# A change to a kernel

A Trainium2 kernel in raw Bass. Each change is traced through the code before it is run; then its result is given, and at the end why.

## The inputs

From the reference program:

~~~python
D_MODEL = 1024
BATCH = 1
SEQ = 256
DEPTH = 2
CHUNK = 64
QBLOCK = 128
HEAD_DIM = 64
N_GROUPS = 4
GROUP_HEADS = D_MODEL // (N_GROUPS * HEAD_DIM)
GROUP_WIDTH = GROUP_HEADS * HEAD_DIM
D_MIX = N_GROUPS * GROUP_WIDTH
IDX_HEADS = 8
IDX_DIM = 32
TOPK_MAX = 256
T5_BUCKETS = 32
T5_MAX_DIST = 128
Q_LORA = 192
KV_LORA = 128
MLA_NOPE = HEAD_DIM
MLA_ROPE = HEAD_DIM // 2
MLA_V = HEAD_DIM
ROPE_THETA = 10000.0
LEFT_CHUNKS = 8
MAX_REL = 256
N_EXPERTS = 64
TOP_K = 8
D_EXPERT = D_MODEL // 4
D_SHARED = D_EXPERT
ROUTED_SCALE = 2.5
ALPHA = (2 * DEPTH) ** 0.25
BETA = (8 * DEPTH) ** -0.25
LN_EPS = 1e-5
RMS_EPS = 1e-6
IN_SIZES = (3 * GROUP_WIDTH, GROUP_HEADS, 3 * GROUP_WIDTH, IDX_HEADS * IDX_DIM, IDX_DIM, IDX_HEADS,
            Q_LORA, KV_LORA, MLA_ROPE, 3 * GROUP_WIDTH)
IN_SPLITS = tuple(int(v) for v in np.cumsum(IN_SIZES)[:-1])
D_IN = sum(IN_SIZES)
kernel_name = 'hybrid_fox_dsa_mla_chunkband_moe_deepnorm'
_drawn_inputs = setup_inputs
def setup_inputs(seed: int = 0) -> dict:
    key = jax.random.key(seed)
    ks = jax.random.split(key, 20)
    def nrm(k, shape, scale):
        return jax.random.normal(k, shape, jnp.float32) * scale
    return {
        'x': nrm(ks[0], (BATCH, SEQ, D_MODEL), 1.0),
        'w_in': nrm(ks[1], (DEPTH, D_MODEL, D_IN), D_MODEL ** -0.5),
        'b_forget': jax.random.uniform(ks[2], (DEPTH, GROUP_HEADS), jnp.float32, 1.0, 4.0),
        'mla_q_norm': 1.0 + nrm(ks[3], (DEPTH, Q_LORA), 0.02),
        'mla_kv_norm': 1.0 + nrm(ks[4], (DEPTH, KV_LORA), 0.02),
        'w_mla_uq': nrm(ks[5], (DEPTH, Q_LORA, GROUP_HEADS * (MLA_NOPE + MLA_ROPE)), Q_LORA ** -0.5),
        'w_mla_ukv': nrm(ks[6], (DEPTH, KV_LORA, GROUP_HEADS * (MLA_NOPE + MLA_V)), KV_LORA ** -0.5),
        't5_rel_bias': nrm(ks[7], (T5_BUCKETS, GROUP_HEADS), 0.5),
        'chunk_rel_bias': nrm(ks[8], (DEPTH, GROUP_HEADS, 2 * MAX_REL + 1), 0.5),
        'w_out': nrm(ks[9], (DEPTH, D_MIX, D_MODEL), BETA * D_MIX ** -0.5),
        'ln1_g': 1.0 + nrm(ks[10], (DEPTH, D_MODEL), 0.02),
        'ln1_b': nrm(ks[11], (DEPTH, D_MODEL), 0.02),
        'w_router': nrm(ks[12], (DEPTH, D_MODEL, N_EXPERTS), D_MODEL ** -0.5),
        'router_bias': nrm(ks[13], (DEPTH, N_EXPERTS), 0.01),
        'w_exp_gu': nrm(ks[14], (DEPTH, N_EXPERTS, D_MODEL, 2 * D_EXPERT), D_MODEL ** -0.5),
        'w_exp_down': nrm(ks[15], (DEPTH, N_EXPERTS, D_EXPERT, D_MODEL), BETA * D_EXPERT ** -0.5),
        'w_sh_gu': nrm(ks[16], (DEPTH, D_MODEL, 2 * D_SHARED), D_MODEL ** -0.5),
        'w_sh_down': nrm(ks[17], (DEPTH, D_SHARED, D_MODEL), BETA * D_SHARED ** -0.5),
        'ln2_g': 1.0 + nrm(ks[18], (DEPTH, D_MODEL), 0.02),
        'ln2_b': nrm(ks[19], (DEPTH, D_MODEL), 0.02),
    }
def setup_inputs(seed=0):
    import zlib
    import numpy as np
    out = dict(_drawn_inputs(seed))
    spreads = {}
    factors = {'mla_q_norm': 8.0, 'mla_kv_norm': 8.0}
    for name, (base, spread) in spreads.items():
        noise = np.random.default_rng([zlib.crc32(name.encode()), seed]).standard_normal(out[name].shape)
        drawn = base * np.exp(spread * noise) if base else spread * noise
        out[name] = __import__('jax').numpy.asarray(drawn.astype(out[name].dtype))
    for name, factor in factors.items():
        out[name] = (out[name] * factor).astype(out[name].dtype)
    return out
~~~

## The kernel

This version passes the check below. Parts that the changes do not touch are left out, as marked.

~~~python
from contextlib import ExitStack
import concourse.bass as bass
from concourse import mybir
# ... lines 4 to 9 stand in the diff
P = 128
BIG = -1e30
TAKEN = -3e38
# ... lines 13 to 16 left out
def build(nc, x, w_in, b_forget, mla_q_norm, mla_kv_norm, w_mla_uq, w_mla_ukv, t5_rel_bias,
          chunk_rel_bias, w_out, ln1_g, ln1_b, w_router, router_bias, w_exp_gu, w_exp_down,
          w_sh_gu, w_sh_down, ln2_g, ln2_b, rope_tab, t5_onehot, ones_row, out):
    _, SEQ, D = x.shape
    DEPTH = w_in.shape[0]
    NE, FF = w_exp_gu.shape[1], w_exp_down.shape[2]
    NT = SEQ // P
    KC = D // P
# ... lines 25 to 46 left out
    NIN = len(UNITS)
    NOUT = D // 256
    NPRE = NIN + NOUT
    RING = 6
    SLOT_F = KC * (256 + NH)
    TOPK = 8
    NIT = NE // 4
    HALF = P // 2
    U12 = 3 * 4
    SH = 3
    NEXT = NPRE + SH
    def slot(k):
        return (k + RING - (NPRE + 3) % RING) % RING
# ... lines 60 to 64 left out
    B0, B1, A0, C10, C20, A1, C11, C21, BD, AD, C1D, C2D = range(U12)
# ... lines 66 to 70 left out
    with ctx:
        at = [nc.sbuf_base + (-nc.sbuf_base) % 64]
        def sb(name, shape, dt=F32, where=None):
            cur = at if where is None else where
            size = 4
            for n in shape[1:]:
                size *= n
            t = nc.alloc_sbuf_tensor_at(name, shape, dt, offset=cur[0])
            cur[0] += size + (-size) % 32
            return t
        def sem(name):
            return ctx.enter_context(nc.semaphore(name))
        x_tok = sb("x_tok", [P, NT, D])
# ... lines 84 to 88 left out
        ident = sb("ident", [P, P])
        causal = sb("causal", [P, SEQ])
        block = sb("block", [P, SEQ])
        head_rows = sb("head_rows", [NH, NH, P])
# ... lines 93 to 99 stand in the diff
        number = sb("number", [NE, P])
        rank_at = sb("rank_at", [NE, NE])
# ... lines 102 to 124 left out
        order = sb("order", [1, NE], I32)
        square = sb("square", [P, QL])
        t5_w = sb("t5_w", [32, NH])
        raw_r = sb("raw_r", [P, RING, SLOT_F], F32R, where=list(at))
# ... lines 129 to 131 left out
        KB8 = UNIT_F * 4
# ... lines 133 to 140 stand in the diff
        at_b_hi = sb("at_b_hi", [P, FC, P], F32R, where=mo)
        at_b_lo = sb("at_b_lo", [P, FC, P], F32R, where=mo)
# ... lines 143 to 149 stand in the diff
        row_b = sb("row_b", [P, 2, SEQ], where=mo)
        row_c = sb("row_c", [P, 2, SEQ], where=mo)
# ... lines 152 to 157 stand in the diff
        count_t = sb("count_t", [NE, SEQ], where=mo)
        key_row = sb("key_row", [NE, NE], where=mo)
# ... lines 160 to 166 stand in the diff
        w2 = [shared_base + KC * 2 * FF * 4]
        w_hi_even = sb("w_hi_even", [P, KC * 256], F32R, where=list(w2))
        w_hi_late = sb("w_hi_late", [P, 2, KC * 256], F32R, where=[shared_base + 3 * KC * 2 * FF * 4])
        x_t = sb("x_t", [P, KC, SEQ], where=w2)
# ... lines 171 to 218 left out
        sw = setup_base
# ... lines 220 to 225 stand in the diff
        consts_loaded = sem("consts_loaded")
        pool_step = sem("pool_step")
        consts_built = sem("consts_built")
        t5_ps = sem("t5_ps")
        t5_sb = sem("t5_sb")
        t5_stored = sem("t5_stored")
        t5_loaded = sem("t5_loaded")
        raw_loaded = [sem(f"raw_loaded{s}") for s in range(RING)]
        params_loaded = sem("params_loaded")
        ln2_loaded = sem("ln2_loaded")
# ... lines 236 to 238 left out
        def layer_sem(name, n, start=0):
            s = sem(name)
            PER[s], START[s] = n, start
            return s
        split_done = layer_sem("split_done", SH + 6 * NIT)
        hi_done = layer_sem("hi_done", SH + 6 * NIT)
        unit_used = layer_sem("unit_used", SH + U12 * NIT, RING)
# ... lines 246 to 291 left out
        x_t_sb = layer_sem("x_t_sb", 1)
# ... lines 293 to 301 stand in the diff
        perm_ready = layer_sem("perm_ready", 1)
        order_ps = layer_sem("order_ps", 1)
        order_ready = layer_sem("order_ready", 1)
# ... lines 305 to 320 stand in the diff
        place_b_ready = layer_sem("place_b_ready", NIT)
        place_c_ready = layer_sem("place_c_ready", NIT)
# ... lines 323 to 342 left out
        def done(layer, s, k):
            return layer * PER[s] + k + START[s]
        def unit_loaded(layer, k, extra=0):
# ... lines 346 to 372 left out
        def piece_slot(s, piece, ring=raw):
            return ring[:, s, 0:UNIT_F].rearrange("p (c n) -> p c n", c=4 if piece < 2 else FC)
        def hi_slot(n, piece):
            return w_hi[n % 3][:].rearrange("p (c n) -> p c n", c=4 if piece < 2 else FC)
# ... lines 377 to 386 left out
        def _(sp):
# ... lines 388 to 390 left out
            with sp.Fori(0, DEPTH) as layer:
                sp.lower_ap_dma(w_in_unit(layer, 7))
                for k in range(NEXT):
# ... lines 394 to 398 left out
                    if k < RING:
                        sp.wait_ge(unit_used, done(layer, unit_used, slot(k) - RING + 1))
                    else:
                        read(sp, layer, k - RING)
                    if k < NIN:
                        n = UNITS[k][1]
                        sp.dma_start(in_slot(k, n), w_in_unit(layer, k)).then_inc(raw_loaded[slot(k)], 16)
                    elif k < NPRE:
                        c0 = 256 * (k - NIN)
                        sp.dma_start(in_slot(k, 256),
                                     w_out[layer, :, c0:c0 + 256].rearrange("(c p) n -> p c n", p=P))\
                            .then_inc(raw_loaded[slot(k)], 16)
                    else:
                        u = k - NPRE
                        sp.dma_start(piece_slot(slot(k), u), expert_sources(w_sh_gu[layer], w_sh_down[layer])[u])\
                            .then_inc(raw_loaded[slot(k)], 16)
                sp.wait_ge(x_mid, done(layer, x_mid, NT))
                sp.dma_start(ln_g[:], ln2_g[layer].partition_broadcast(P)).then_inc(ln2_loaded, 16)
                sp.dma_start(ln_b[:], ln2_b[layer].partition_broadcast(P)).then_inc(ln2_loaded, 16)
                def ranked_expert(it, c):
                    return sp.value_load(order[0:1, bass.ds(it * 4 + c, 1)], min_val=0, max_val=NE - 1)
                def load_piece(it, j, expert):
# ... lines 421 to 428 stand in the diff
                sp.wait_ge(order_ready, done(layer, order_ready, 1))
                sp.sem_inc(order_turn, 1)
                expert = {}
                for j in range(RING):
                    if CLASS[j] not in expert:
                        expert[CLASS[j]] = ranked_expert(0, CLASS[j])
                    if j < 3:
                        read(sp, layer, NEXT + j - RING)
                    else:
                        sp.wait_ge(unit_used, done(layer, unit_used, j - 2))
# ... lines 439 to 454 stand in the diff
                            expert[CLASS[j]] = ranked_expert(it + 1, CLASS[j])
# ... lines 456 to 467 stand in the diff
            sp.wait_ge(x_stored, 16 * NT)
        @prog.gpsimd
        def _(pool):
            pool.memset(ident[:], 0.0).then_inc(pool_step, 1)
            pool.memset(causal[:], 0.0).then_inc(pool_step, 1)
# ... lines 473 to 479 stand in the diff
                pool.iota(slot_col[HALF * h:HALF * (h + 1), 1:2], [[0, 1]], base=1, channel_multiplier=1,
                          allow_small_or_imprecise_dtypes=True)
            pool.drain()
            pool.iota(tie_row[:], [[-1, NE]], base=NE - 1, channel_multiplier=0, allow_small_or_imprecise_dtypes=True)
            pool.iota(tie_col[:], [[0, 1]], base=NE - 1, channel_multiplier=-1, allow_small_or_imprecise_dtypes=True)
            pool.iota(number[:], [[0, P]], base=0, channel_multiplier=1, allow_small_or_imprecise_dtypes=True)
            for c, (base, step) in enumerate(((0, 1), (NIT, 1), (2 * NIT, 2), (2 * NIT + 1, 2))):
                last = pool.iota(rank_at[:].rearrange("p (i c) -> p i c", c=4)[:, :, c], [[step, NIT]], base=base,
                                 channel_multiplier=0, allow_small_or_imprecise_dtypes=True)
            last.then_inc(consts_built, 1)
            pool.wait_ge(pool_step, 4)
            pool.affine_select(out=ident[:], in_=ident[:], compare_op=ALU.not_equal, fill=1.0, base=0,
                               pattern=[[-1, P]], channel_multiplier=1).then_inc(consts_built, 1)
            pool.affine_select(out=causal[:], in_=causal[:], compare_op=ALU.is_ge, fill=BIG, base=P,
                               pattern=[[-1, SEQ]], channel_multiplier=1).then_inc(consts_built, 1)
            pool.memset(block[0:CHUNK, SEQ - CHUNK:SEQ], BIG).then_inc(consts_built, 1)
            pool.affine_select(out=head_rows[:], in_=head_rows[:], compare_op=ALU.not_equal, fill=1.0, base=0,
                               pattern=[[-1, NH], [0, P]], channel_multiplier=1).then_inc(consts_built, 1)
            with pool.Fori(0, DEPTH) as layer:
                def split_lo(k, hi_ready=w_hi_ready, before=0):
                    for half in range(2):
                        full, hi, lo = half_of(k, half)
# ... lines 502 to 505 left out
                for i in range(STEPS):
                    if i < 2:
# ... lines 508 to 511 left out
                        pool.sem_inc(out_turn, 1)
# ... lines 513 to 520 left out
                    part = slice(2 * place, 2 * place + 2), slice(t * P, (t + 1) * P)
                    pool.wait_ge(pv_sb, done(layer, pv_sb, i + 1))
                    pool.tensor_tensor(x_lo[:, part[0], part[1]], mixed_t[:, part[0], part[1]], x_hi[:, part[0], part[1]],
# ... lines 524 to 535 stand in the diff
            nc.tensor.matmul(ps[0:NH, 7, 0:HANKEL], t5_w[:], t5_hot[:], start=True, stop=True).then_inc(t5_ps, 1)
# ... lines 537 to 539 left out
            def transpose_x(layer, bank, tile_ready, before, signal):
                for t in range(NT):
                    pe.wait_ge(tile_ready, done(layer, tile_ready, before + t))
                    for b in range(4):
# ... lines 544 to 546 left out
                        if t == NT - 1:
                            last.then_inc(signal, 1)
# ... lines 549 to 568 left out
            with pe.Fori(0, DEPTH) as layer:
# ... lines 570 to 704 left out
                def dense_gate_up(f, chunks, x_part, hi, lo, first, final):
                    o = ps[:, f // 2, SEQ * (f % 2):SEQ * (f % 2 + 1)]
                    for i, c in enumerate(chunks):
                        h, l = hi[:, i, f * P:(f + 1) * P], lo[:, i, f * P:(f + 1) * P]
                        nc.tensor.matmul(o, h, x_hi[:, c, :], start=(first and i == 0), stop=False, skip_group_check=True)
# ... lines 710 to 717 stand in the diff
                        last = dense_gate_up(f, range(4 * u, 4 * u + 4), u, hi_slot(u, u), piece_slot(slot(NPRE + u), u, raw_r),
                                             f % 2 == 0 and u == 0, u == 1)
                        if f == 2 * FC - 1:
                            last.then_inc(unit_used, 1)
                def dense_down(t, hi, lo):
                    for half in range(2):
                        for c in range(FC):
                            ah, al = a_hi[:, c, t * P:(t + 1) * P], a_lo[:, c, t * P:(t + 1) * P]
                            dh, dl = hi[:, c, half * 512:(half + 1) * 512], lo[:, c, half * 512:(half + 1) * 512]
                            for lhs, rhs in ((ah, dh), (al, dh), (ah, dl)):
# ... lines 728 to 740 stand in the diff
                            last = nc.tensor.matmul(ps[:, 4 + 2 * t + half, :], place[:, t * P:(t + 1) * P],
                                                    part[:, half * 512:(half + 1) * 512], start=False, stop=False,
# ... lines 743 to 761 left out
                shared_gate_up(2)
                pe.wait_ge(perm_ready, done(layer, perm_ready, 1))
                pe.wait_ge(mask_t_sb, done(layer, mask_t_sb, 1))
                nc.tensor.matmul(ps[:, 2, 0:NE], number[:], perm[:], start=True, stop=True).then_inc(order_ps, 1)
# ... lines 766 to 790 stand in the diff
                    for u, j in enumerate((B0, B1)):
                        pe.wait_ge(xb_lo_sb, done(layer, xb_lo_sb, it * 2 + (u + 1)))
                        pe.wait_ge(split_done, cast(layer, split_done, it, j))
                        hi, lo = weights(j)
# ... lines 795 to 799 left out
                        last.then_inc(unit_used, 1)
                    def dense_piece(u, j):
                        pe.wait_ge(split_done, cast(layer, split_done, it, j))
                        hi, lo = weights(j)
# ... lines 804 to 809 stand in the diff
                        last = nc.tensor.transpose(ps[:, 2, c * P:(c + 1) * P], a_b[:, c * P:(c + 1) * P], ident[:])
                    last.then_inc(b_t_ps, 1)
                    def pair_piece(u, pair):
                        for j in pair:
                            pe.wait_ge(*piece_loaded(layer, it, j))
                        for i in range(4):
                            c = 4 * u + i
                            for h, j in enumerate(pair):
                                last = nc.tensor.matmul(ps[HALF * h:HALF * (h + 1), 3, :], xc[:, c, HALF * h:HALF * (h + 1)],
                                                        piece_slot(j % RING, u)[:, i, :], start=(c == 0), stop=(c == KC - 1))
                                if i == 3:
                                    last.then_inc(unit_used, 1)
# ... lines 822 to 827 left out
                    hi, lo = weights(BD)
# ... lines 829 to 841 left out
                    last.then_inc(unit_used, 1)
# ... lines 843 to 850 left out
                    for half in range(2):
                        for c in range(FC):
                            for h, j in enumerate((C1D, C2D)):
                                last = nc.tensor.matmul(ps[HALF * h:HALF * (h + 1), 2 + half, :], at_c[:, c, HALF * h:HALF * (h + 1)],
                                                        piece_slot(j % RING, 2)[:, c, half * 512:(half + 1) * 512],
                                                        start=(c == 0), stop=(c == FC - 1))
                                if half == 1 and c == FC - 1:
                                    last.then_inc(unit_used, 1)
# ... lines 859 to 866 stand in the diff
                        last = scatter(place_c, t)
# ... lines 868 to 875 stand in the diff
        @prog.scalar
        def _(act):
# ... lines 878 to 880 left out
            nc.scalar.copy(t5_row[:], ps[0:NH, 7, 0:HANKEL]).then_inc(t5_sb, 1)
            act.wait_ge(t5_sb, 1)
            act.dma_start(t5_dram, t5_row[:]).then_inc(t5_stored, 16)
            with act.Fori(0, DEPTH) as layer:
                def split_pre(k, halves=range(2)):
                    s, n = unit_loaded(layer, k)
                    act.wait_ge(s, n)
                    for half in halves:
                        full, hi, _ = half_of(k, half)
                        nc.scalar.copy(hi, full).then_inc(w_hi_ready, 1)
                split_pre(0)
                for b in range(4):
                    act.wait_ge(xt_ps, done(layer, xt_ps, b + 1))
                    nc.scalar.copy(x_hi[:, 2 * b:2 * b + 2, :].rearrange("p c t -> p (c t)"), ps[:, b, :]).then_inc(xt_hi_sb, 1)
# ... lines 895 to 912 left out
                def bank(j):
# ... lines 914 to 984 left out
                for i in range(STEPS + 2):
                    if i < STEPS:
# ... lines 987 to 990 left out
                        for h in range(NH):
                            last = nc.scalar.activation(probs[:, i % 2, h, 0:P * (t + 1)], logits[:, i % 2, h, 0:P * (t + 1)],
                                                        ACT.Exp, bias=neg_max[:, i % 2, h:h + 1],
                                                        accum_out=row_sum[:, i % 2, h:h + 1])
# ... lines 995 to 1022 left out
                for b in range(4):
                    act.wait_ge(xt2_ps, done(layer, xt2_ps, b + 1))
                    nc.scalar.copy(x_hi[:, 2 * b:2 * b + 2, :].rearrange("p c t -> p (c t)"), ps[:, 4 + b, :]).then_inc(x_hi_sb, 1)
# ... lines 1026 to 1038 left out
                for t in range(NT):
                    last = nc.scalar.copy(by_expert[:, 0, t * P:(t + 1) * P], ps[t * NE:(t + 1) * NE, 3, SEQ:SEQ + P])
                last.then_inc(gates_t_sb, 1)
# ... lines 1042 to 1049 stand in the diff
                act.dma_start(ranked_dram, ranked[:]).then_inc(ranked_stored, 16)
# ... lines 1051 to 1066 stand in the diff
                    act.wait_ge(b_ready, done(layer, b_ready, it))
                    nc.scalar.activation(silu_b[:], ps[:, 2, 0:FF], ACT.Silu).then_inc(silu_b_done, 1)
                    high(it, A1)
                    act.wait_ge(b_t_ps, done(layer, b_t_ps, it + 1))
                    nc.scalar.copy(at_b_hi[:].rearrange("p c s -> p (c s)"), ps[:, 2, 0:FF]).then_inc(b_t_hi_sb, 1)
                    high(it, BD)
                    act.wait_ge(unit_used, used(layer, it, A1))
                    silu_dense(it + 1)
                    high(it, AD)
                    act.wait_ge(unit_used, used(layer, it, C21))
# ... lines 1077 to 1079 left out
                    nc.scalar.copy(o_hi[:, 0:512], ps[:, 0, :]).then_inc(b_out_hi_sb, 1)
                    act.wait_ge(unit_used, used(layer, it, BD))
                    nc.scalar.copy(o_hi[:, 512:D], ps[:, 1, :]).then_inc(b_out_hi_sb, 1)
                    act.wait_ge(c_t_ps, done(layer, c_t_ps, it + 1))
                    nc.scalar.copy(at_c[:].rearrange("p c s -> p (c s)"), ps[:, 2, 0:FF]).then_inc(c_t_sb, 1)
# ... lines 1085 to 1087 left out
                    act.wait_ge(c_half_ps, done(layer, c_half_ps, it + 1))
                    nc.scalar.copy(o_hi[:, 0:512], ps[:, 2, :]).then_inc(c_out_hi_sb, 1)
# ... lines 1090 to 1099 stand in the diff
                for t in range(NT):
                    act.wait_ge(var_ready, done(layer, var_ready, 4 + t))
                    nc.scalar.activation(rstd[:, t, :], rstd[:, t, :], ACT.Sqrt).then_inc(root_ready, 1)
        @prog.vector
        def _(dve):
            nc.vector.memset(zeros[:].bitcast(F32), 0.0)
            dve.wait_ge(consts_built, 6)
            def layer_norm(layer, t, base, signal, roots):
# ... lines 1108 to 1110 left out
                dve.drain()
                for half in range(2):
                    nc.vector.bn_stats(stats[:, t, half, :], x_tok[:, t, half * 512:(half + 1) * 512])
                dve.drain()
                nc.vector.bn_aggr(mean_var[:, t, :], stats[:, t, :, :])
                dve.drain()
# ... lines 1117 to 1124 left out
            with dve.Fori(0, DEPTH) as layer:
# ... lines 1126 to 1265 left out
                dve.drain()
                nc.vector.tensor_scalar(biased[:], biased[:], TAKEN, None, ALU.is_equal).then_inc(mask_ready, 1)
                dve.drain()
# ... lines 1269 to 1271 left out
                dve.drain()
                nc.vector.tensor_scalar(key_row[:], key_row[:], key_col[:], None, ALU.is_gt)
                dve.drain()
                nc.vector.tensor_reduce(rank[:], key_row[:], AX_X, ALU.add)
                dve.drain()
                nc.vector.tensor_scalar(perm[:], rank_at[:], rank[:], None, ALU.is_equal).then_inc(perm_ready, 1)
                nc.vector.tensor_tensor(scores[:], scores[:], biased[:], ALU.mult)
                dve.drain()
                nc.vector.tensor_reduce(gate_sum[:, :, 0], scores[:], AX_X, ALU.add)
                dve.drain()
                nc.vector.reciprocal(gate_sum[:], gate_sum[:])
                dve.drain()
                for t in range(NT):
# ... lines 1285 to 1330 stand in the diff
                    return nc.vector.scalar_tensor_tensor(picked[:, col, :], row[:, 1, :], slot_col[:, col:col + 1], row[:, 0, :],
                                                          ALU.is_equal, ALU.mult, accum_out=gate[:])
                def out_lo(ready, sb_done, it, bank):
                    for half in range(2):
                        part = slice(half * 512, (half + 1) * 512)
                        dve.wait_ge(ready, done(layer, ready, it * 2 + (half + 1)))
# ... lines 1337 to 1357 stand in the diff
                    nc.vector.tensor_tensor(gated[:], up, row_a[:].unsqueeze(1).to_broadcast([P, FC, SEQ]), ALU.mult)
                    dve.drain()
# ... lines 1360 to 1367 left out
                    if not final:
                        low(it + 1, B0)
# ... lines 1370 to 1378 stand in the diff
                dve.wait_ge(ln2_loaded, (layer + 1) * 32)
# ... lines 1380 to 1394 left out
def _t5_onehot(buckets, seq, width):
# ... lines 1396 to 1398 left out
    half = buckets // 2
# ... lines 1400 to 1424 left out
~~~

## The check

Each version is built for the chip and then run in the instruction-level simulator with its race detector on. The run must end, and the outputs must be finite and agree with the reference within bounds. A version can fail by a data race, a semaphore race, a deadlock, NaN or inf, wrong values, a read of memory that it has not written, or a refusal by the build. The simulator fills memory that was never written with NaN and refuses most reads of bytes that still belong to an earlier tile.

## Change 1, to the kernel above

~~~diff
--- before.py
+++ after.py
@@ -4,6 +4,7 @@
 F32 = mybir.dt.float32
 F32R = mybir.dt.float32r
 I32 = mybir.dt.int32
+U32 = mybir.dt.uint32
 ALU = mybir.AluOpType
 ACT = mybir.ActivationFunctionType
 AX_X = mybir.AxisListType.X
@@ -93,7 +94,7 @@
         rope_cs = sb("rope_cs", [P, NT, 2, RH])
         zeros = sb("zeros", [P, P], F32R)
         ones = sb("ones", [P, NE])
-        slot_row = sb("slot_row", [P, P])
+        token_row = sb("token_row", [P, SEQ])
         slot_col = sb("slot_col", [P, 2])
         tie_row = sb("tie_row", [NE, NE])
         tie_col = sb("tie_col", [NE, 1])
@@ -133,8 +134,8 @@
         shared_end = shared_base + 12 * KB8
         w_hi = [sb(f"w_hi{i}", [P, UNIT_F], F32R, where=[shared_base + o * KB8]) for i, o in enumerate((0, 1, 3))]
         mo = [shared_base + 4 * KB8]
-        xk_hi = sb("xk_hi", [P, NT, KC, P], F32R, where=mo)
-        xk_lo = sb("xk_lo", [P, NT, KC, P], F32R, where=mo)
+        xg_b = sb("xg_b", [P, D], where=mo)
+        xg_c = sb("xg_c", [P, D], where=mo)
         xb_hi = sb("xb_hi", [P, KC, P], F32R, where=mo)
         xb_lo = sb("xb_lo", [P, KC, P], F32R, where=mo)
         xc = sb("xc", [P, KC, P], where=mo)
@@ -143,7 +144,6 @@
         at_c = sb("at_c", [P, FC, P], where=mo)
         o_hi = sb("o_hi", [P, D], F32R, where=mo)
         o_lo = sb("o_lo", [P, D], F32R, where=mo)
-        hot = sb("hot", [P, NT, SEQ], F32R, where=mo)
         place_b = sb("place_b", [P, SEQ], F32R, where=mo)
         place_c = sb("place_c", [P, SEQ], F32R, where=mo)
         row_a = sb("row_a", [P, SEQ], where=mo)
@@ -152,6 +152,10 @@
         gate_b = sb("gate_b", [P, 1], where=mo)
         gate_c = sb("gate_c", [P, 1], where=mo)
         picked = sb("picked", [P, 2, SEQ], where=mo)
+        found = sb("found", [P, 2, SEQ], where=mo)
+        token = sb("token", [P, 2], where=mo)
+        token_b = sb("token_b", [P, 1], U32, where=mo)
+        token_c = sb("token_c", [P, 1], U32, where=mo)
         ranked = sb("ranked", [NE, 2, SEQ], where=mo)
         by_expert = sb("by_expert", [NE, 2, SEQ], where=mo)
         mask_t = sb("mask_t", [NE, SEQ], where=mo)
@@ -160,7 +164,6 @@
         key_col = sb("key_col", [NE, 1], where=mo)
         rank = sb("rank", [NE, 1], where=mo)
         perm = sb("perm", [NE, NE], where=mo)
-        pos_tok = sb("pos_tok", [P, NT, NE], where=mo)
         assert mo[0] <= shared_end, (mo[0], shared_end)
         assert shared_end <= nc.sbuf_usable_end, (shared_end, nc.sbuf_usable_end)
         w = [shared_base]
@@ -220,6 +223,7 @@
         t5_hot = sb("t5_hot", [32, HANKEL], where=sw)
         t5_row = sb("t5_row", [NH, HANKEL], where=sw)
         ps = ctx.enter_context(nc.psum_tensor("ps", [P, 8, 512], F32))
+        x_rows = nc.dram_tensor("x_by_token", (SEQ, D), F32, kind="Internal").ap()
         t5_dram = nc.dram_tensor("t5_by_distance", (NH, HANKEL), F32, kind="Internal").ap()
         ranked_dram = nc.dram_tensor("gates_by_rank", (NE, 2, SEQ), F32, kind="Internal").ap()
         x_loaded = sem("x_loaded")
@@ -293,9 +297,10 @@
         router_ps = layer_sem("router_ps", 1)
         scores_ready = layer_sem("scores_ready", 1)
         gates_ready = layer_sem("gates_ready", 1)
-        xk_turn = sem("xk_turn")
+        pool_turn = sem("pool_turn")
         order_turn = sem("order_turn")
-        xk_ready = layer_sem("xk_ready", 1)
+        rank_turn = sem("rank_turn")
+        x_rows_stored = layer_sem("x_rows_stored", 16 * NT)
         mask_ready = layer_sem("mask_ready", 1)
         count_ps = layer_sem("count_ps", 1)
         mask_t_sb = layer_sem("mask_t_sb", 1)
@@ -305,16 +310,19 @@
         gates_t_ps = layer_sem("gates_t_ps", 1)
         gates_t_sb = layer_sem("gates_t_sb", 1)
         pos_ready = layer_sem("pos_ready", 1)
-        pos_tok_ps = layer_sem("pos_tok_ps", 1)
         ranked_ps = layer_sem("ranked_ps", 1)
         ranked_sb = layer_sem("ranked_sb", 1)
         ranked_stored = layer_sem("ranked_stored", 16)
         row_a_loaded = layer_sem("row_a_loaded", 16 * NIT)
         row_b_loaded = layer_sem("row_b_loaded", 16 * NIT)
         row_c_loaded = layer_sem("row_c_loaded", 32 * NIT)
-        hot_ready = layer_sem("hot_ready", NIT)
-        gather_ps = layer_sem("gather_ps", 2 * NIT)
+        token_ready = layer_sem("token_ready", NIT)
+        xg_b_loaded = layer_sem("xg_b_loaded", 16 * NIT)
+        xg_c_loaded = layer_sem("xg_c_loaded", 16 * NIT)
+        xb_ps = layer_sem("xb_ps", NIT)
+        xc_ps = layer_sem("xc_ps", NIT)
         xb_hi_sb = layer_sem("xb_hi_sb", 2 * NIT)
+        xc_sb = layer_sem("xc_sb", NIT)
         xb_lo_sb = layer_sem("xb_lo_sb", 2 * NIT)
         silu_a_done = layer_sem("silu_a_done", 1 + NIT)
         a_ready = layer_sem("a_ready", 1 + NIT, 1)
@@ -421,8 +429,9 @@
                     e = expert[CLASS[j]]
                     sp.dma_start(piece_slot(j % RING, PIECE[j]), expert_sources(w_exp_gu[layer, e], w_exp_down[layer, e])[PIECE[j]])\
                         .then_inc(raw_loaded[j % RING], 16)
-                def load_rows(it):
+                def load_row_a(it):
                     sp.dma_start(row_a[:], ranked_dram[it * 4, 0].partition_broadcast(P)).then_inc(row_a_loaded, 16)
+                def load_rows_bc(it):
                     sp.dma_start(row_b[:], ranked_dram[it * 4 + 1].partition_broadcast(P)).then_inc(row_b_loaded, 16)
                     sp.dma_start(row_c[0:HALF], ranked_dram[it * 4 + 2].partition_broadcast(HALF)).then_inc(row_c_loaded, 16)
                     sp.dma_start(row_c[HALF:P], ranked_dram[it * 4 + 3].partition_broadcast(HALF)).then_inc(row_c_loaded, 16)
@@ -439,16 +448,21 @@
                     load_piece(0, j, expert)
                     if j == A0:
                         sp.wait_ge(ranked_stored, done(layer, ranked_stored, 16))
-                        load_rows(0)
-                def second_half(it):
+                        load_rows_bc(0)
+                        load_row_a(0)
+                def second_half(it, more):
                     expert = {}
                     for j in range(RING, U12):
                         if CLASS[j] not in expert:
                             expert[CLASS[j]] = ranked_expert(it, CLASS[j])
                         sp.wait_ge(unit_used, used(layer, it, j - RING))
                         load_piece(it, j, expert)
+                        if j == C11 and more:
+                            sp.wait_ge(place_c_ready, done(layer, place_c_ready, it + 1))
+                            sp.sem_inc(order_turn, 1)
+                            load_rows_bc(it + 1)
                 with sp.Fori(0, NIT - 1) as it:
-                    second_half(it)
+                    second_half(it, True)
                     expert = {}
                     for j in range(RING):
                         if CLASS[j] not in expert:
@@ -456,12 +470,10 @@
                         sp.wait_ge(unit_used, used(layer, it, j + RING))
                         load_piece(it + 1, j, expert)
                         if j == A0:
-                            sp.wait_ge(place_c_ready, done(layer, place_c_ready, it + 1))
-                            sp.sem_inc(order_turn, 1)
                             sp.wait_ge(a_ready, done(layer, a_ready, it + 2))
                             sp.sem_inc(order_turn, 1)
-                            load_rows(it + 1)
-                second_half(NIT - 1)
+                            load_row_a(it + 1)
+                second_half(NIT - 1, False)
             sp.wait_ge(x_next, done(DEPTH, x_next, 0))
             for t in range(NT):
                 sp.dma_start(out[0, t * P:(t + 1) * P, :], x_tok[:, t, :]).then_inc(x_stored, 16)
@@ -473,7 +485,7 @@
             pool.memset(block[:], 0.0).then_inc(pool_step, 1)
             pool.memset(head_rows[:], 0.0).then_inc(pool_step, 1)
             pool.memset(ones[:], 1.0).then_inc(consts_built, 1)
-            pool.iota(slot_row[:], [[1, P]], base=1, channel_multiplier=0, allow_small_or_imprecise_dtypes=True)
+            pool.iota(token_row[:], [[1, SEQ]], base=0, channel_multiplier=0, allow_small_or_imprecise_dtypes=True)
             pool.iota(slot_col[:, 0:1], [[0, 1]], base=1, channel_multiplier=1, allow_small_or_imprecise_dtypes=True)
             for h in range(2):
                 pool.drain()
@@ -524,12 +536,17 @@
                                        ALU.subtract).then_inc(mixed_lo_sb, 1)
                 for t in range(NT):
                     pool.wait_ge(x_mid, done(layer, x_mid, t + 1))
-                    pool.sem_inc(xk_turn, 1)
-                    by_chunk = x_tok[:, t, :].rearrange("p (q c) -> p c q", c=KC)
-                    pool.tensor_copy(xk_hi[:, t], by_chunk)
-                    pool.drain()
-                    last = pool.tensor_tensor(xk_lo[:, t], by_chunk, xk_hi[:, t], ALU.subtract)
-                last.then_inc(xk_ready, 1)
+                    pool.sem_inc(pool_turn, 1)
+                    pool.dma_start(x_rows[t * P:(t + 1) * P, :], x_tok[:, t, :]).then_inc(x_rows_stored, 16)
+                pool.wait_ge(x_rows_stored, done(layer, x_rows_stored, 16 * NT))
+                pool.sem_inc(pool_turn, 1)
+                with pool.Fori(0, NIT) as it:
+                    pool.wait_ge(token_ready, done(layer, token_ready, it + 1))
+                    pool.sem_inc(pool_turn, 1)
+                    pool.indirect_dma_start(xg_b[:], None, x_rows, bass.IndirectOffsetOnAxis(ap=token_b[:, 0:1], axis=0))\
+                        .then_inc(xg_b_loaded, 16)
+                    pool.indirect_dma_start(xg_c[:], None, x_rows, bass.IndirectOffsetOnAxis(ap=token_c[:, 0:1], axis=0))\
+                        .then_inc(xg_c_loaded, 16)
         @prog.tensor
         def _(pe):
             pe.wait_ge(t5_loaded, 32)
@@ -710,8 +727,8 @@
                         nc.tensor.matmul(o, h, x_lo[:, c, :], start=False, stop=False, skip_group_check=True)
                         last = nc.tensor.matmul(o, l, x_hi[:, c, :], start=False, stop=(final and i == 3), skip_group_check=True)
                     return last
-                def shared_gate_up(f):
-                    for u in range(2):
+                def shared_gate_up(f, units=range(2)):
+                    for u in units:
                         if f == 0:
                             pe.wait_ge(split_done, done(layer, split_done, u + 1))
                             pe.wait_ge(xt2_sb, done(layer, xt2_sb, 2 * u + 2))
@@ -728,13 +745,10 @@
                                 last = nc.tensor.matmul(ps[:, 4 + 2 * t + half, :], lhs, rhs, start=False, stop=False,
                                                         skip_group_check=True)
                     return last
-                def gather(it, part, bank):
-                    for c in range(4 * part, 4 * part + 4):
-                        o = ps[:, bank + c % 4 // 2, SEQ * (c % 2):SEQ * (c % 2 + 1)]
-                        for t in range(NT):
-                            nc.tensor.matmul(o, xk_hi[:, t, c, :], hot[:, t, :], start=(t == 0), stop=False)
-                            last = nc.tensor.matmul(o, xk_lo[:, t, c, :], hot[:, t, :], start=False, stop=(t == NT - 1))
-                    last.then_inc(gather_ps, 1)
+                def gathered_t(x, bank, signal):
+                    for c in range(KC):
+                        last = nc.tensor.transpose(ps[:, bank + c // 4, P * (c % 4):P * (c % 4 + 1)], x[:, c:D:KC], ident[:])
+                    last.then_inc(signal, 1)
                 def scatter(place, t):
                     for half in range(2):
                         for part in (o_hi, o_lo):
@@ -766,25 +780,23 @@
                 pe.wait_ge(gates_ready, done(layer, gates_ready, 1))
                 nc.tensor.transpose(ps[0:NT * NE, 3, SEQ:SEQ + P], scores[:].rearrange("p t n -> p (t n)"), ident[:])\
                     .then_inc(gates_t_ps, 1)
-                shared_gate_up(3)
+                shared_gate_up(3, (0,))
                 pe.wait_ge(pos_ready, done(layer, pos_ready, 1))
                 pe.wait_ge(gates_t_sb, done(layer, gates_t_sb, 1))
                 pe.wait_ge(order_ready, done(layer, order_ready, 1))
-                for t in range(NT):
-                    last = nc.tensor.matmul(ps[:, 3, t * NE:(t + 1) * NE], by_expert[:, 1, t * P:(t + 1) * P], perm[:],
-                                            start=True, stop=True)
-                last.then_inc(pos_tok_ps, 1)
+                pe.sem_inc(rank_turn, 1)
                 nc.tensor.matmul(ps[0:NE, 2, :], perm[:], by_expert[:].rearrange("p a t -> p (a t)"), start=True, stop=True)\
                     .then_inc(ranked_ps, 1)
-                pe.wait_ge(xk_ready, done(layer, xk_ready, 1))
-                pe.wait_ge(ranked_sb, done(layer, ranked_sb, 1))
-                pe.wait_ge(hot_ready, done(layer, hot_ready, 1))
-                gather(0, 0, 2)
+                shared_gate_up(3, (1,))
                 pe.wait_ge(a_ready, done(layer, a_ready, 1))
                 pe.wait_ge(split_done, done(layer, split_done, SH))
-                dense_down(0, hi_slot(2, 2), piece_slot(slot(NPRE + 2), 2, raw_r))
-                gather(0, 1, 0)
-                dense_down(1, hi_slot(2, 2), piece_slot(slot(NPRE + 2), 2, raw_r)).then_inc(unit_used, 1)
+                for t in range(NT):
+                    last = dense_down(t, hi_slot(2, 2), piece_slot(slot(NPRE + 2), 2, raw_r))
+                last.then_inc(unit_used, 1)
+                pe.wait_ge(xg_b_loaded, done(layer, xg_b_loaded, 16))
+                gathered_t(xg_b, 2, xb_ps)
+                pe.wait_ge(xg_c_loaded, done(layer, xg_c_loaded, 16))
+                gathered_t(xg_c, 0, xc_ps)
                 def weights(j):
                     return hi_slot(CAST[j], PIECE[j]), piece_slot(j % RING, PIECE[j], raw_r)
                 def step(it, final):
@@ -804,6 +816,7 @@
                         for f in range(2 * FC):
                             last = dense_gate_up(f, range(4 * u, 4 * u + 4), u, hi, lo, f % 2 == 0 and u == 0, u == 1)
                         last.then_inc(unit_used, 1)
+                    pe.wait_ge(xc_sb, done(layer, xc_sb, it + 1))
                     dense_piece(0, A0)
                     pe.wait_ge(b_ready, done(layer, b_ready, it + 1))
                     for c in range(FC):
@@ -859,8 +872,8 @@
                         if half == 0:
                             last.then_inc(c_half_ps, 1)
                     if not final:
-                        pe.wait_ge(hot_ready, done(layer, hot_ready, it + 2))
-                        gather(it + 1, 0, 0)
+                        pe.wait_ge(xg_b_loaded, done(layer, xg_b_loaded, it * 16 + 32))
+                        gathered_t(xg_b, 0, xb_ps)
                     pe.wait_ge(place_c_ready, done(layer, place_c_ready, it + 1))
                     pe.wait_ge(c_out_sb, done(layer, c_out_sb, it * 2 + 2))
                     for t in range(NT):
@@ -868,8 +881,9 @@
                         if final:
                             last.then_inc((tile0_done, moe_done)[t], 1)
                     if not final:
-                        pe.wait_ge(xb_lo_sb, done(layer, xb_lo_sb, it * 2 + 3))
-                        gather(it + 1, 1, 0)
+                        pe.wait_ge(xb_lo_sb, done(layer, xb_lo_sb, it * 2 + 4))
+                        pe.wait_ge(xg_c_loaded, done(layer, xg_c_loaded, it * 16 + 32))
+                        gathered_t(xg_c, 0, xc_ps)
                 with pe.Fori(0, NIT - 1) as it:
                     step(it, False)
                 step(NIT - 1, True)
@@ -1042,8 +1056,6 @@
                 def silu_dense(n):
                     act.wait_ge(a_ready, done(layer, a_ready, n))
                     nc.scalar.activation(silu[:].rearrange("p c t -> p (c t)"), ps[:, 0, :], ACT.Silu).then_inc(silu_a_done, 1)
-                act.wait_ge(unit_used, done(layer, unit_used, 2))
-                silu_dense(0)
                 act.wait_ge(ranked_ps, done(layer, ranked_ps, 1))
                 nc.scalar.copy(ranked[:].rearrange("p a t -> p (a t)"), ps[0:NE, 2, :]).then_inc(ranked_sb, 1)
                 act.wait_ge(ranked_sb, done(layer, ranked_sb, 1))
@@ -1051,16 +1063,23 @@
                 def high(it, j):
                     act.wait_ge(*piece_loaded(layer, it, j))
                     nc.scalar.copy(w_hi[CAST[j] % 3][:], raw[:, j % RING, 0:UNIT_F]).then_inc(hi_done, 1)
-                def gathered(it, part, bank):
-                    act.wait_ge(gather_ps, done(layer, gather_ps, it * 2 + (part + 1)))
-                    o = ps[:, bank:bank + 2, :].rearrange("p a (c n) -> p (a c) n", c=2)
-                    nc.scalar.copy(xb_hi[:, 4 * part:4 * part + 4, :], o[:, :, 0:P])
-                    nc.scalar.copy(xc[:, 4 * part:4 * part + 4, :], o[:, :, P:2 * P]).then_inc(xb_hi_sb, 1)
-                gathered(0, 0, 2)
+                def gathered_b(it, bank):
+                    act.wait_ge(xb_ps, done(layer, xb_ps, it + 1))
+                    for half in range(2):
+                        nc.scalar.copy(xb_hi[:, 4 * half:4 * half + 4, :].rearrange("p c s -> p (c s)"), ps[:, bank + half, :])\
+                            .then_inc(xb_hi_sb, 1)
+                def gathered_c(it, bank):
+                    act.wait_ge(xc_ps, done(layer, xc_ps, it + 1))
+                    for half in range(2):
+                        last = nc.scalar.copy(xc[:, 4 * half:4 * half + 4, :].rearrange("p c s -> p (c s)"), ps[:, bank + half, :])
+                    last.then_inc(xc_sb, 1)
+                act.wait_ge(unit_used, done(layer, unit_used, 2))
+                silu_dense(0)
                 high(0, B0)
-                gathered(0, 1, 0)
                 high(0, B1)
+                gathered_b(0, 2)
                 act.wait_ge(unit_used, done(layer, unit_used, SH))
+                gathered_c(0, 0)
                 high(0, A0)
                 def step(it, final):
                     act.wait_ge(unit_used, used(layer, it, B1))
@@ -1090,10 +1109,10 @@
                     act.wait_ge(unit_used, used(layer, it, C2D))
                     nc.scalar.copy(o_hi[:, 512:D], ps[:, 3, :]).then_inc(c_out_hi_sb, 1)
                     if not final:
-                        gathered(it + 1, 0, 0)
+                        gathered_b(it + 1, 0)
                         act.wait_ge(unit_used, used(layer, it, AD))
                         high(it + 1, A0)
-                        gathered(it + 1, 1, 0)
+                        gathered_c(it + 1, 0)
                 with act.Fori(0, NIT - 1) as it:
                     step(it, False)
                 step(NIT - 1, True)
@@ -1285,46 +1304,47 @@
                     last = nc.vector.tensor_scalar(scores[:, t, :], scores[:, t, :], gate_sum[:, t, :], ROUTED_SCALE,
                                                    ALU.mult, ALU.mult)
                 last.then_inc(gates_ready, 1)
+                dve.wait_ge(order_ps, done(layer, order_ps, 1))
+                nc.vector.tensor_copy(order[:], ps[0:1, 2, 0:NE]).then_inc(order_ready, 1)
                 dve.wait_ge(mask_t_sb, done(layer, mask_t_sb, 1))
                 nc.vector.tensor_tensor_scan(count_t[:], mask_t[:], mask_t[:], 0.0, ALU.add, ALU.max)
                 dve.drain()
                 nc.vector.tensor_tensor(by_expert[:, 1, :], count_t[:], mask_t[:], ALU.mult).then_inc(pos_ready, 1)
-                dve.wait_ge(order_ps, done(layer, order_ps, 1))
-                nc.vector.tensor_copy(order[:], ps[0:1, 2, 0:NE]).then_inc(order_ready, 1)
                 shared_lo(2)
-                def hots(it):
-                    for t in range(NT):
-                        for c, (lo, n) in ((1, (0, P)), (2, (P, HALF)), (3, (P + HALF, HALF))):
-                            last = nc.vector.tensor_scalar(hot[:, t, lo:lo + n], slot_row[:, 0:n],
-                                                           pos_tok[:, t, bass.ds(it * 4 + c, 1)], None, ALU.is_equal)
-                    last.then_inc(hot_ready, 1)
+                def tokens(it):
+                    dve.wait_ge(row_b_loaded, done(layer, row_b_loaded, it * 16 + 16))
+                    dve.wait_ge(row_c_loaded, done(layer, row_c_loaded, it * 32 + 32))
+                    for i, row in enumerate((row_b, row_c)):
+                        nc.vector.scalar_tensor_tensor(found[:, i, :], row[:, 1, :], slot_col[:, i:i + 1], token_row[:],
+                                                       ALU.is_equal, ALU.mult, accum_out=token[:, i:i + 1])
+                    dve.drain()
+                    nc.vector.tensor_copy(token_b[:], token[:, 0:1])
+                    nc.vector.tensor_copy(token_c[:], token[:, 1:2]).then_inc(token_ready, 1)
                 def dense_gated(n):
                     dve.drain()
                     nc.vector.tensor_copy(a_hi[:], gated[:])
                     dve.drain()
                     nc.vector.tensor_tensor(a_lo[:], gated[:], a_hi[:], ALU.subtract).then_inc(a_ready, 1)
                 up = ps[:, 1, :].rearrange("p (c t) -> p c t", c=FC)
-                dve.wait_ge(pos_tok_ps, done(layer, pos_tok_ps, 1))
-                nc.vector.tensor_copy(pos_tok[:].rearrange("p t n -> p (t n)"), ps[:, 3, 0:NT * NE])
-                dve.drain()
-                hots(0)
                 dve.wait_ge(silu_a_done, done(layer, silu_a_done, 1))
                 nc.vector.tensor_tensor(gated[:], up, silu[:], ALU.mult)
                 dense_gated(0)
+                tokens(0)
                 def low(it, j):
                     dve.wait_ge(hi_done, cast(layer, hi_done, it, j))
                     s = j % RING
                     nc.vector.tensor_tensor(raw_r[:, s, 0:UNIT_F], raw[:, s, 0:UNIT_F], w_hi[CAST[j] % 3][:], ALU.subtract)\
                         .then_inc(split_done, 1)
-                def gathered_lo(it, part, bank):
-                    dve.wait_ge(xb_hi_sb, done(layer, xb_hi_sb, it * 2 + (part + 1)))
-                    o = ps[:, bank:bank + 2, :].rearrange("p a (c n) -> p (a c) n", c=2)[:, :, 0:P]
-                    nc.vector.tensor_tensor(xb_lo[:, 4 * part:4 * part + 4, :], o, xb_hi[:, 4 * part:4 * part + 4, :],
-                                            ALU.subtract).then_inc(xb_lo_sb, 1)
-                gathered_lo(0, 0, 2)
+                def gathered_lo(it, bank):
+                    for half in range(2):
+                        dve.wait_ge(xb_hi_sb, done(layer, xb_hi_sb, it * 2 + (half + 1)))
+                        part = xb_lo[:, 4 * half:4 * half + 4, :].rearrange("p c s -> p (c s)")
+                        nc.vector.tensor_tensor(part, ps[:, bank + half, :],
+                                                xb_hi[:, 4 * half:4 * half + 4, :].rearrange("p c s -> p (c s)"), ALU.subtract)\
+                            .then_inc(xb_lo_sb, 1)
                 low(0, B0)
-                gathered_lo(0, 1, 0)
                 low(0, B1)
+                gathered_lo(0, 2)
                 low(0, A0)
                 def places(place, row, gate, col):
                     nc.vector.tensor_scalar(place[:], row[:, 1, :], slot_col[:, col:col + 1], None, ALU.is_equal)
@@ -1337,21 +1357,19 @@
                         nc.vector.tensor_tensor(o_lo[:, part], ps[:, bank + half, :], o_hi[:, part], ALU.subtract)\
                             .then_inc(sb_done, 1)
                 def step(it, final):
-                    dve.wait_ge(row_b_loaded, done(layer, row_b_loaded, it * 16 + 16))
                     places(place_b, row_b, gate_b, 0).then_inc(place_b_ready, 1)
-                    dve.wait_ge(row_c_loaded, done(layer, row_c_loaded, it * 32 + 32))
                     places(place_c, row_c, gate_c, 1).then_inc(place_c_ready, 1)
                     dve.drain()
                     dve.wait_ge(silu_b_done, done(layer, silu_b_done, it + 1))
                     dve.wait_ge(b_t_ps, done(layer, b_t_ps, it))
                     nc.vector.scalar_tensor_tensor(a_b[:], silu_b[:], gate_b[:], ps[:, 2, FF:2 * FF], ALU.mult, ALU.mult)\
                         .then_inc(b_ready, 1)
-                    if not final:
-                        hots(it + 1)
                     low(it, A1)
                     dve.wait_ge(b_t_hi_sb, done(layer, b_t_hi_sb, it + 1))
                     nc.vector.tensor_tensor(at_b_lo[:].rearrange("p c s -> p (c s)"), ps[:, 2, 0:FF],
                                             at_b_hi[:].rearrange("p c s -> p (c s)"), ALU.subtract).then_inc(b_t_sb, 1)
+                    if not final:
+                        tokens(it + 1)
                     low(it, BD)
                     dve.wait_ge(row_a_loaded, done(layer, row_a_loaded, it * 16 + 16))
                     dve.wait_ge(unit_used, used(layer, it, A1))
@@ -1370,9 +1388,8 @@
                         low(it + 1, B1)
                     out_lo(c_out_hi_sb, c_out_sb, it, 2)
                     if not final:
-                        gathered_lo(it + 1, 0, 0)
+                        gathered_lo(it + 1, 0)
                         low(it + 1, A0)
-                        gathered_lo(it + 1, 1, 0)
                 with dve.Fori(0, NIT - 1) as it:
                     step(it, False)
                 step(NIT - 1, True)
~~~

### Trace

1. Hunks in order.
- `U32` is added. `slot_row` [P,P] becomes `token_row` [P,SEQ].
- `xk_hi`, `xk_lo`, `hot` and `pos_tok` go. `xg_b`, `xg_c`, `found`, `token`, `token_b` and `token_c` arrive in `mo`. DRAM `x_rows` arrives.
- Semaphores `xk_*`, `hot_ready`, `gather_ps` and `pos_tok_ps` go. `x_rows_stored`, `token_ready`, `xg_b_loaded`, `xg_c_loaded`, `xb_ps`, `xc_ps`, `xc_sb` and two turn semaphores arrive.
- SP splits the row loads and moves b/c to the `C11` point of `second_half`.
- Pool stores x rows, then gathers by `token_b` and `token_c`.
- PE replaces the one-hot gather by `gathered_t`, on banks 2-3 then 0-1 first, and on banks 0-1 later.
- ACT splits `gathered` into `gathered_b` and `gathered_c`, and moves `silu_dense(0)`.
- DVE replaces `hots` by `tokens`, moves the `order` copy, lets one `gathered_lo` call do both halves, and drops the row waits at the head of `step`.

2. Space. `mo` loses 8192+8192 bytes of xk, 2048 of `hot` and 512 of `pos_tok`. It gains 4096+4096 of xg, 2048 of `found` and three small tiles. It shrinks by more than 8 KiB. `token_row` adds 512 bytes outside. The base total is left out, but growth there is small.

3. Do tokens carry the right index? `found` is `(row == slot_col) * token_row` summed into `token`. For a filled slot exactly one token matches, giving 0..255. For an empty slot the sum is 0, a valid row, and its gate sums to 0 by the same form in `places`. The `drain` stands before the two copies to U32. The index is in bounds.

4. Layout. The removed code used `"p (q c) -> p c q"`, so feature q*8+c goes to output partition q. `x[:, c:D:KC]` picks the same features, and the fp32 transpose puts q on partitions. Four 128-column blocks fill one 512-column bank, and c//4 selects the bank. ACT copies each bank to chunks 4*half..4*half+3. The layout agrees.

5. First pass on PSUM. The ranked matmul writes bank 2 after `order_ready`, and ACT copies it. The removed `ranked_sb` wait on PE raises a question: can `gathered_t(xg_b, 2)` overwrite bank 2 too early? PE waits `a_ready` 1, which follows `silu_a_done`. ACT issues that silu after its own `act.wait_ge(ranked_sb, ...)`. This is closed, and bank 3 was released by `gates_t_sb`. Banks 0-1 for xc come after the same `a_ready`, when silu and `up` have both been read.

6. Split shared unit. `first` is false for f=3, since f%2==1, so running u=0 and u=1 apart does not clear bank 1 again. `unit_used` is still raised once per u, then once after both `dense_down` calls, making SH=3.

7. Steady PSUM. B0 writing bank 2 waits `xb_lo_sb` it*2+1, and B1 waits it*2+2, so banks 2-3 are read out first. `xc_sb` it+1 guards A0 onto banks 0-1. At the tail, xc's transposes wait `xb_lo_sb` it*2+4, which is both halves of it+1. Counts: 2 per iteration for xb, 1 for xc, matching PER. What releases banks 0-1 before the tail's xb transposes is partly left out; the same two banks were written there by the removed gather.

8. Can the gather for it+1 overwrite `xg_b`, `xg_c` or the token tiles too soon? In step it, `tokens(it + 1)` follows `b_t_hi_sb` it+1, which follows `b_t_ps`, issued on PE after both transposes of it. The Trainium skill's TensorE page states that matmuls start and complete in program order. Closed, and the offsets' reader finished before xg was loaded.

9. Row tiles and deadlock. `load_rows_bc(it+1)` waits `place_c_ready` it+1, raised by the last reader of row_c in `places`; row_b was read before it. For it=0: SP reaches C11 (6) after B0's `unit_used`. DVE opens step 0 with `places` and has already passed `tokens(0)`. `tokens(1)` then waits for rows that SP can issue. ACT's `high(it, A1)` needs piece 5, loaded before piece 6. No cycle appears; a middle trip is alike, and the last passes `more=False`.

10. Waits lost at the head of DVE `step`. `row_b_loaded` and `row_c_loaded` moved to `tokens`, an iteration earlier in DVE order, so the row data is present. The second loss is at the tail: `gathered_lo(it + 1, 1, 0)` used to wait for the second gather, and nothing replaces it. What did that order?

11. PE tail in step 0: wait `xg_b_loaded`, `gathered_t(xg_b, 0, xb_ps)`, wait `place_c_ready` and `c_out_sb`, `last = scatter(place_c, t)` for t=0,1, wait `xb_lo_sb`, then `gathered_t(xg_c, 0, xc_ps)`. The scatter reads `place_c` as `place[:, t * P:(t + 1) * P]`. Previously the second `gather_ps` came after the scatter, so its chain through `xb_hi_sb` told DVE that the reads were over.

12. Now DVE ends step 0 with `gathered_lo(1, 0)` and `low(1, A0)`, and opens step 1 with `places(place_b...)` and `places(place_c...)`. The latter starts with `tensor_scalar(place[:], ...)`; its printed body holds no wait. `gathered_lo(1, 0)` depends on `xb_ps`, raised before the scatter. Does `low(1, A0)` cover it? It waits `hi_done`. ACT's `high(1, A0)` follows `unit_used` for AD and the load of A0, which SP issues after `unit_used` for BD (2+6=8) is met. Both increments precede the scatter. `c_out_sb` runs the other way, DVE to PE.

13. Could `xc_sb` close it? ACT raises it after `xc_ps`, but only PE waits for it. DVE's first wait in step 1 that might follow is `silu_b_done`, after `places`. So the write of `place_c` in step 1 is unordered with PE's eight scatter matmuls of step 0. The same holds between every pair of iterations up to NIT-1. In time DVE has two subtractions and a 2048-element split first, so the write may often land late, but no semaphore enforces it.

14. `place_b`: its scatter lines are left out, so nothing is claimed there. `x_rows` between layers: the last gathers reach PE through `xg_c_loaded`, and the next layer's `x_mid` comes after the final scatter, so that write is ordered.

15. Values, bounds, space and progress hold in the printed lines. The one fault found is the write-after-read on `place_c` opened by dropping the wait on the second gathered half. A race detector is expected to report it at the first iteration boundary; a pass would need that detector to go by lucky timing alone.

Verdict before the run: it fails with a data race (chance of passing: 13 in 100).

### Result

The version failed with a data race.

~~~text
RaceCondition: Single-core race (core 0)
WRITE(place_c_107) without proper synchronization with prior op READ(place_c_107) which is PE instruction #1393, but this WRITE is only synchronized with PE instructions through #1389.
Prior Instruction I-2960 :  PE Matmult out=[dt.float32@ps_set+2560:[[4096, 128], [1, 512]]] in=[dt.float32r@o_lo_105_set+512:[[1024, 128], [1, 512]], dt.float32r@place_c_107_set:[[256, 128], [1, 128]]] start_tensor_calc=False stop_tensor_calc=False tile_size=(128, 128) tile_position=(0, 0) 
Current Instruction I-4325 : DVE TensorScalarPtr out=[dt.float32r@place_c_107_set:[[256, 128], [1, 256]]] in=[dt.float32@row_c_110_set+256:[[512, 128], [1, 256]], dt.float32@slot_col_63_set+1:[[2, 128], [1, 1]]] op0=AluOpType.is_equal reverse0=False op1=AluOpType.bypass reverse1=False apply_transpose=False is_tensor_scalar_addr=False is_scalar_tensor_tensor=False is_tensor_tensor_scan=False negate_second_output=False 
~~~

## Trying a fix

Steps 11 to 13 found this: PE #1393 is tile 0's last `scatter(place_c, t)` matmul (bank 5, `o_lo`), while I-4325, DVE's next `places`, knows PE only through #1389. DVE must wait for `xc_ps`, PE's first signal after both scatters; one wait before `places` guards `place_b` too.

~~~diff
--- before.py
+++ after.py
@@ -1358,4 +1358,5 @@
                             .then_inc(sb_done, 1)
                 def step(it, final):
+                    dve.wait_ge(xc_ps, done(layer, xc_ps, it + 1))
                     places(place_b, row_b, gate_b, 0).then_inc(place_b_ready, 1)
                     places(place_c, row_c, gate_c, 1).then_inc(place_c_ready, 1)
~~~

Count `it + 1` of `xc_ps` is raised by transposes that PE issues after the previous step's scatters, and for `it` 0 by the first pass. Those transposes need `xb_lo_sb`, `token_ready` and row loads that DVE and SP have supplied before this `places`, so no cycle appears. No count or space changes. The remaining risk is a second fault later in the loop or in layer 1, where the new `mo` offsets overlie tiles left out here; it looks small. Chance of passing: 86 in 100.

The patched version passed the check.

The run confirms that waiting for `xc_ps` removes the race and opens no deadlock in the simulator; the patched version was not run on a chip. It cures the fault but adds more order than needed: `place_b`, which no message named, is also held back, so its rewrite can no longer overlap the `xg_c` transposes. The same wait just before `places(place_c, row_c, gate_c, 1)` is another place. The wait need not be for `xc_ps`, as the try put it: `xc_sb`, which ACT raises after `xc_ps`, would also come after the scatters; that was not run.

## Why change 1 failed

The deciding rule is that of the Trainium skill's architecture page: engines synchronize only through semaphores. The original kernel had the same `places` lines. There `gathered_lo(it + 1, 1, 0)` waited, through ACT's `xb_hi_sb`, for a `gather_ps` raised after the scatter. A chip has the same hazard; whether the write lands early enough to corrupt the scatter depends on timing and is not run.

The trace in hindsight. The trace's verdict was right. Steps 10 to 13 decided it: the dropped second-half wait, the PE tail order, and `low(1, A0)` reaching no PE work after the scatter. Recounted: A0 has index 2, so 2+6=8 is BD; the scatter is 2 tiles by 2 halves by 2 parts, eight matmuls; the split is 2048 elements. Step 12's placing of the AD increment before the scatter rests on left-out lines; the message's bound of #1389 supports it. Step 14 left `place_b` open. The failing run reported nothing for its rewrite, which DVE issues before the reported one, but the patched version also waits before it, so its pass does not show that `place_b` was safe without the wait. Step 14's `x_mid` and step 7's release of banks 0-1 relied on unseen lines; the patched version passes with neither altered, so the check objects to neither, which speaks for the simulator only.

To carry over. When a change removes or splits a handoff between two engines, list every buffer whose reuse relied on that wait, including ones the removed code never touched, and check that a remaining wait covers the reader's last access.
